# A change to a kernel

A Trainium2 kernel in Tile. Each change is traced through the code before it is run; then its result is given, and at the end why.

## The inputs

From the reference program:

~~~python
D_MODEL = 1024
BATCH = 1
SEQ = 2048
DEPTH = 2
N_A_LAYERS = DEPTH // 2
N_B_LAYERS = DEPTH - N_A_LAYERS
CHUNK = 128
A_EXPAND = 2
A_WIDTH = A_EXPAND * D_MODEL
A_GROUPS = 16
A_GROUP_DIM = A_WIDTH // A_GROUPS
HEAD_DIM = 64
N_Q_HEADS = D_MODEL // HEAD_DIM
N_KV_HEADS = max(1, N_Q_HEADS // 8)
Q_PER_KV = N_Q_HEADS // N_KV_HEADS
B_WIDTH = N_Q_HEADS * HEAD_DIM
KV_WIDTH = N_KV_HEADS * HEAD_DIM
WINDOW = 128
ROPE_THETA = 10000.0
EPS = 1e-5
kernel_name = "yoco_gmlp_swa_sink_hybrid"
_drawn_inputs = setup_inputs
def setup_inputs(seed: int = 0) -> dict:
    key = jax.random.key(seed)
    ks = jax.random.split(key, 20)
    f32 = jnp.float32
    nrm = lambda k, shp, sc: jax.random.normal(k, shp, f32) * sc
    return {
        "x": nrm(ks[0], (BATCH, SEQ, D_MODEL), 1.0),
        "a_norm_g": 1.0 + nrm(ks[1], (N_A_LAYERS, D_MODEL), 0.02),
        "a_w_in": nrm(ks[2], (N_A_LAYERS, D_MODEL, 3 * A_WIDTH), D_MODEL ** -0.5),
        "a_ln_g": 1.0 + nrm(ks[3], (N_A_LAYERS, A_WIDTH), 0.02),
        "a_ln_b": nrm(ks[4], (N_A_LAYERS, A_WIDTH), 0.02),
        "a_ws": nrm(ks[5], (N_A_LAYERS, A_GROUPS, CHUNK, CHUNK), 0.5 * CHUNK ** -0.5),
        "a_bs": 1.0 + nrm(ks[6], (N_A_LAYERS, A_GROUPS, CHUNK), 0.02),
        "a_w_out": nrm(ks[7], (N_A_LAYERS, A_WIDTH, D_MODEL), 0.5 * A_WIDTH ** -0.5),
        "kv_norm_g": 1.0 + nrm(ks[8], (D_MODEL,), 0.02),
        "w_kv": nrm(ks[9], (D_MODEL, 2 * KV_WIDTH), D_MODEL ** -0.5),
        "b_kv": nrm(ks[10], (2 * KV_WIDTH,), 0.02),
        "b_norm_g": 1.0 + nrm(ks[11], (N_B_LAYERS, D_MODEL), 0.02),
        "b_w_in": nrm(ks[12], (N_B_LAYERS, D_MODEL, 2 * B_WIDTH), D_MODEL ** -0.5),
        "b_bq": nrm(ks[13], (N_B_LAYERS, B_WIDTH), 0.02),
        "b_sinks": nrm(ks[14], (N_B_LAYERS, N_Q_HEADS), 1.0),
        "b_w_out": nrm(ks[15], (N_B_LAYERS, B_WIDTH, D_MODEL), B_WIDTH ** -0.5),
        "final_norm_g": 1.0 + nrm(ks[16], (D_MODEL,), 0.02),
    }
def setup_inputs(seed=0):
    import zlib
    import numpy as np
    out = dict(_drawn_inputs(seed))
    spreads = {}
    factors = {'a_norm_g': 5.861,
     'a_ln_g': 8.0,
     'a_ln_b': 8.0,
     'a_bs': 8.0,
     'kv_norm_g': 8.0,
     'b_kv': 4.956,
     'b_norm_g': 8.0,
     'b_bq': 8.0,
     'b_sinks': 64.0,
     'final_norm_g': 8.179}
    for name, (base, spread) in spreads.items():
        noise = np.random.default_rng([zlib.crc32(name.encode()), seed]).standard_normal(out[name].shape)
        drawn = base * np.exp(spread * noise) if base else spread * noise
        out[name] = __import__('jax').numpy.asarray(drawn.astype(out[name].dtype))
    for name, factor in factors.items():
        out[name] = (out[name] * factor).astype(out[name].dtype)
    return out
~~~

## The kernel

This version passes the check below. Parts that the changes do not touch are left out, as marked.

~~~python
import heapq
from collections import deque
from contextlib import ExitStack
import numpy as np
import concourse.bass as bass
import concourse.tile as tile
from concourse import mybir
from concourse._compat import with_exitstack
from concourse.masks import make_identity
F32 = mybir.dt.float32
F32R = mybir.dt.float32r
I32 = mybir.dt.int32
AF = mybir.ActivationFunctionType
ALU = mybir.AluOpType
P = 128
S = 2048
D = 1024
KD = D // P
TB = 512
NB = S // TB
# ... lines 21 to 26 stand in the diff
EPS = 1e-5
# ... lines 28 to 44 stand in the diff
T_PV = 3
K_T = 5
# ... lines 47 to 67 stand in the diff
            nc.sync.dma_start(dst, src)
            return
        with tc.issue_after(chain[0]):
            chain[0] = nc.sync.dma_start(dst, src).ins
    def slot(dt=F32):
        return gen.tile([P, TB], dt, name="s", tag="s")
    def bank():
        return psum.tile([P, 512], F32, name="ps", tag="ps")
    ident = glob.tile([P, P], F32, name="ident")
    make_identity(nc, ident)
    ident_r = glob.tile([P, P], F32R, name="ident_r")
    V.tensor_copy(ident_r, ident)
    ones = glob.tile([P, P], F32, name="ones")
    V.memset(ones, 1.0)
# ... lines 82 to 84 left out
    V.tensor_copy(ones_r, ones)
# ... lines 86 to 88 left out
    V.memset(neghalf, -0.5)
    warm = glob.tile([P, 1], F32, name="warm")
    A.activation(warm, neghalf, AF.Square)
    g_sb = glob.tile([P, 4, KD], F32, name="g_sb")
    chain[0] = nc.sync.dma_start(g_sb, gains).ins
    a_g, kv_g, b_g, f_g = (g_sb[:, i, :] for i in range(4))
    def split(hi, lo, src, lo_eng=None):
        A.copy(hi, src)
        (lo_eng or V).tensor_tensor(lo, src, hi.bitcast(F32), ALU.subtract)
    def mm3(ps, ah, al, bh, bl, first, last):
# ... lines 99 to 104 stand in the diff
        heapq.heappush(events, (when, len(seq), fn))
        seq.append(0)
    seq = []
    def after(n, fn):
        at(now[0] + n, fn)
    def half():
        now[0] += 1
        while events and events[0][0] <= now[0]:
# ... lines 113 to 119 stand in the diff
            if kind == "k" and j == 0:
                order += wkvD
            elif kind == "q" and j == 0:
                order += wqgD[2 * i:2 * i + 2]
            elif kind == "g":
                order.append(wqgD[8 + 2 * i + j])
        order += [wbo[i] for i in range(8)]
    ready = deque()
    wraw = [None]
    pos = [0]
    def fetch():
        if pos[0] >= len(order):
            return
        src = order[pos[0]]
        pos[0] += 1
        w = wpool.tile([P, 2048], F32R, name="w")
        wh, wl = w[:, :1024], w[:, 1024:]
        if src.shape[-1] == 2048:
            G.dma_start(w, src)
        else:
            raw = wraw[0].tile([P, 1024], F32, name="w_raw", bufs=W_RAW_BUFS)
            load(raw, src)
            split(wh, wl, raw)
        ready.append((wh, wl))
    def weights():
        while len(ready) < LOOKAHEAD:
            if pos[0] >= len(order):
                break
            fetch()
        return ready.popleft()
    def sumsq_step(acc, src, eng=G):
        sq = slot()
        A.activation(sq, src, AF.Square)
        if acc is None:
            return sq
        eng.tensor_tensor(acc, acc, sq, ALU.add)
        return acc
    def by_token(mean, n):
        dg = slot()[:, :n * P].rearrange("p (c t) -> p c t", c=n)
        idb = ident[:, None, :].broadcast_to([P, n, P])
        V.tensor_tensor(dg, mean.rearrange("p (c t) -> p c t", c=n), idb, ALU.mult)
        m4 = sm.tile([P, n], F32, name="m4")
        V.tensor_reduce(m4, dg, mybir.AxisListType.X, ALU.add)
        V.tensor_scalar(m4, m4, EPS, None, ALU.add)
        r4 = sm.tile([P, n], F32, name="r4")
        G.tensor_tensor(r4, m4, neghalf.broadcast_to([P, n]), ALU.pow)
        return r4, dg, idb
    def rnorm(acc, done, wait=RN1, wait2=RN2, on_r4=None):
        ah, al = slot(F32R), slot(F32R)
        split(ah, al, acc, G)
        def first():
            ps = bank()
            PE.matmul(ps, inv_r, ah, start=True, stop=False)
            PE.matmul(ps, inv_r, al, start=False, stop=True)
            r4, _, idb = by_token(ps, TT)
            if on_r4:
                on_r4(r4)
            parts = []
            r4h = sm.tile([P, TT], F32R, name="r4h")
            V.tensor_copy(r4h, r4)
            r4l = sm.tile([P, TT], F32, name="r4l")
            V.tensor_tensor(r4l, r4, r4h.bitcast(F32), ALU.subtract)
            for z in (r4h.bitcast(F32), r4l):
                d = slot(F32R)
                V.tensor_tensor(d.rearrange("p (c t) -> p c t", c=TT), idb,
                                z[:, :, None].broadcast_to([P, TT, P]), ALU.mult)
                parts.append(d)
            def second():
                ps2 = bank()
                PE.matmul(ps2, ones_r, parts[0], start=True, stop=False)
                PE.matmul(ps2, ones_r, parts[1], start=False, stop=True)
                r = slot()
                A.copy(r, ps2)
                done(r)
            after(wait2, second)
        after(wait, first)
    def proj(xh, xl):
        wh, wl = weights()
        ps = bank()
        for k in range(KD):
            ks = slice(k * P, (k + 1) * P)
            mm3(ps, wh[:, ks], wl[:, ks], xh[k], xl[k], k == 0, k == KD - 1)
# ... lines 202 to 207 stand in the diff
            if not box:
                r = slot()
                nc.sync.dma_start(r, rD[b])
                box.append(r)
# ... lines 212 to 238 stand in the diff
            return t
        def stat_steps(b, done):
            acc = [None]
            def step(k):
                acc[0] = sumsq_step(acc[0], load_x(b, k))
# ... lines 244 to 264 stand in the diff
        pre_jobs += [(wqg[i], wqgD[i], b_g, 8) for i in range(8, 16)]
        def prescale():
            if not pre_jobs:
                return
# ... lines 269 to 282 stand in the diff
                pss = [bank() for _ in range(TT)]
                for u in range(4):
                    wh, wl = weights()
                    wh = wh.rearrange("p (k n) -> p k n", k=2)
                    wl = wl.rearrange("p (k n) -> p k n", k=2)
                    for t in range(TT):
                        for k2 in range(2):
                            k = 2 * u + k2
                            ts = slice(t * P, (t + 1) * P)
                            mm3(pss[t], xh[k][:, ts], xl[k][:, ts], wh[:, k2, :], wl[:, k2, :], k == 0, k == KD - 1)
                        if t % 2:
# ... lines 294 to 305 stand in the diff
                ve = sm.tile([P, 1], F32, name="ve")
                V.tensor_scalar(ve, mv[:, 1:2], EPS, None, ALU.add)
                rs = sm.tile([P, 1], F32, name="rs")
                G.tensor_tensor(rs, ve, neghalf, ALU.pow)
# ... lines 310 to 331 stand in the diff
                xr = slot()
                nc.sync.dma_start(xr, xT[b, n])
                ps = bank()
                for c in range(NJ):
                    if c % 8 == 0:
                        wh, wl = weights()
                    cs = slice((c % 8) * P, (c % 8 + 1) * P)
                    mm3(ps, wh[:, cs], wl[:, cs], yh[c], yl[c], c == 0, c == NJ - 1)
                    if c % 4 == 3:
                        half()
                V.tensor_tensor(xr, ps, xr, ALU.add)
                G.dma_start(hD[b][n], xr)
                acc = sumsq_step(acc, xr)
# ... lines 345 to 351 stand in the diff
                fetch()
            h, l = slot(F32R), slot(F32R)
            A.activation(h, raws[k], AF.Copy, scale=a_g[:, k:k + 1])
            V.scalar_tensor_tensor(l, raws[k], a_g[:, k:k + 1], h.bitcast(F32), ALU.mult, ALU.subtract)
# ... lines 356 to 363 stand in the diff
            if k == KD - 1:
                rnorm(box[0], first_xn, 8 - now[0], 4, r4.append)
        for k in range(KD):
# ... lines 367 to 393 stand in the diff
                hn0 = ([], [])
                for k, f in enumerate(hn_steps(0, *hn0)):
                    after(k + 4, f)
            outproj_a(b, yh, yl)
    bc = ctx.enter_context(tc.tile_pool(name="bc", bufs=1))
    qp = ctx.enter_context(tc.tile_pool(name="qp", bufs=2))
    wraw[0] = ctx.enter_context(tc.tile_pool(name="raw", bufs=W_RAW_BUFS))
    msk = bc.tile([P, 3, P], F32, name="msk")
    nc.sync.dma_start(msk, masks)
    bq_sb = bc.tile([P, D], F32, name="bq_sb")
    nc.sync.dma_start(bq_sb, bq.partition_broadcast(P))
    bkv_sb = bc.tile([P, 256], F32, name="bkv_sb")
    nc.sync.dma_start(bkv_sb, bkv.partition_broadcast(P))
    sink_sb = bc.tile([P, 16], F32, name="sink_sb")
    nc.sync.dma_start(sink_sb, sinks.partition_broadcast(P))
# ... lines 409 to 412 left out
    def rope(src, nh, t0, nt, tab):
        cs = tab[:, 0, t0:t0 + nt, None, :].broadcast_to([P, nt, nh, HD])
        sn = tab[:, 1, t0:t0 + nt, None, :].broadcast_to([P, nt, nh, HD])
        n = nt * nh * HD
        a, bb = slot()[:, :n], slot()[:, :n]
        av, bv = (z.rearrange("p (t h d) -> p t h d", t=nt, h=nh) for z in (a, bb))
        V.tensor_tensor(av, src, cs, ALU.mult)
        V.tensor_tensor(bv, src, sn, ALU.mult)
        a2, b2 = (z.rearrange("p (n f d) -> p n f d", f=2, d=32) for z in (a, bb))
        V.tensor_tensor(a2[:, :, 0, :], a2[:, :, 0, :], b2[:, :, 1, :], ALU.subtract)
        V.tensor_tensor(a2[:, :, 1, :], a2[:, :, 1, :], b2[:, :, 0, :], ALU.add)
        return a
    def natural(ps, t2, t, w2, hh, hl):
        for k in range(KD):
            wh, wl = w2[k // 4]
            ks = slice((k % 4) * 256, (k % 4 + 1) * 256)
            ts = slice(t * P, (t + 1) * P)
            mm3(ps[:, t2 * 256:(t2 + 1) * 256], hh[k][:, ts], hl[k][:, ts], wh[:, ks], wl[:, ks], k == 0, k == KD - 1)
        half()
    def kv_piece(b, tp, w2, hh, hl, tab):
        if not w2:
            w2.extend([weights(), weights()])
        ps = bank()
        for t2 in range(2):
            natural(ps, t2, 2 * tp + t2, w2, hh, hl)
# ... lines 438 to 445 left out
        for t2 in range(2):
            sl = (c0 + t2) % RING
            ks = slot(F32R).rearrange("p (h s r d) -> p h s r d", h=2, s=2, r=2)
            src = kr[:, t2, :, None, :].broadcast_to([P, 2, 2, HD])
            A.copy(ks[:, :, 0], src)
            V.tensor_tensor(ks[:, :, 1], src, ks[:, :, 0].bitcast(F32), ALU.subtract)
            kss.append(ks)
            vsrc = kv3[:, t2, P:2 * P].rearrange("p (h d) -> p h d", h=2)
            A.copy(vst[:, sl, :, 0, :], vsrc)
            A.copy(vst[:, sl, :, 2, :], vsrc)
            V.tensor_tensor(vst[:, sl, :, 1, :], vsrc, vst[:, sl, :, 0, :].bitcast(F32), ALU.subtract)
        def turn():
            for t2 in range(2):
                sl = (c0 + t2) % RING
                pst = bank().bitcast(F32R)
                for i in range(4):
                    PE.transpose(pst[:, i * P:(i + 1) * P], kss[t2][:, i // 2, i % 2].rearrange("p r d -> p (r d)"),
                                 ident_r)
                A.copy(kst[:, :, :, sl, :], pst.bitcast(F32).rearrange("p (h s k) -> p h s k", h=2, s=2))
        after(K_T, turn)
    def q_piece(b, q, tp, w2, hh, hl, qT, tab):
        if not w2:
            w2.extend([weights(), weights()])
        ps = bank()
        for t2 in range(2):
            natural(ps, t2, 2 * tp + t2, w2, hh, hl)
        qs = slot()
        V.tensor_tensor(qs.rearrange("p (t n) -> p t n", t=2), ps.rearrange("p (t n) -> p t n", t=2),
                        bq_sb[:, None, q * 256:(q + 1) * 256].broadcast_to([P, 2, 256]), ALU.add)
        qr = rope(qs.rearrange("p (t h d) -> p t h d", t=2, h=4), 4, 2 * tp, 2, tab)
        qr = qr.rearrange("p (t h d) -> p t h d", t=2, h=4)
        sts = []
        for t2 in range(2):
            st = slot(F32R).rearrange("p (h s d) -> p h s d", h=4, s=2)
            A.copy(st[:, :, 0, :], qr[:, t2])
            V.tensor_tensor(st[:, :, 1, :], qr[:, t2], st[:, :, 0, :].bitcast(F32), ALU.subtract)
            sts.append(st)
        def turn():
            for t2 in range(2):
                pst = bank().bitcast(F32R)
                for h in range(4):
                    PE.transpose(pst[:, h * P:(h + 1) * P], sts[t2][:, h].rearrange("p s d -> p (s d)"), ident_r)
                t = slot(F32R)
# ... lines 489 to 496 stand in the diff
        ic = int(cur != 0)
        band = slice(0, RING, RING - 1) if cur == 0 else slice(prv, cur + 1)
        kv = q // 2
        mx = sm.tile([P, 4], F32, name="mx")
        den = sm.tile([P, 4], F32, name="den")
        pn = slot()
        pss = []
        for par in range(2):
            ps = bank()
            for i in range(2):
# ... lines 507 to 509 left out
                PE.matmul(o, lq, kst[:, kv, 0, band, :], start=True, stop=False)
                PE.matmul(o, lq, kst[:, kv, 1, band, :], start=False, stop=True)
            s4 = ps.rearrange("p (i a k) -> p i a k", i=2, a=2)
            own, sel = s4[:, :, ic, :], s4[:, :, 1 - ic, :]
            if c == 0:
                V.copy_predicated(sel, msk[:, 1, None, :].broadcast_to([P, 2, P]).bitcast(I32),
                                  msk[:, 2, None, :].broadcast_to([P, 2, P]))
            V.copy_predicated(sel, msk[:, 0, None, :].broadcast_to([P, 2, P]).bitcast(I32), own)
            V.tensor_reduce(mx[:, 2 * par:2 * par + 2], sel, mybir.AxisListType.X, ALU.max)
            pss.append(sel)
        sk = sink_sb[:, 4 * q:4 * q + 4]
        m = sm.tile([P, 4], F32, name="m")
        V.scalar_tensor_tensor(m, mx, SC, sk, ALU.mult, ALU.max)
        nm = sm.tile([P, 4], F32, name="nm")
        V.tensor_scalar(nm, m, -1.0, None, ALU.mult)
        es = sm.tile([P, 4], F32, name="es")
        V.tensor_tensor(es, sk, m, ALU.subtract)
        for i in range(4):
            A.activation(pn[:, i * P:(i + 1) * P], pss[i // 2][:, i % 2, :], AF.Exp, bias=nm[:, i:i + 1], scale=SC,
                         accum_out=den[:, i:i + 1])
        A.activation(es, es, AF.Exp)
        V.tensor_tensor(den, den, es, ALU.add)
        rd = sm.tile([P, 4], F32, name="rd")
        V.reciprocal(rd, den)
        p4 = pn.rearrange("p (h k) -> p h k", h=4)
        G.tensor_tensor(p4, p4, rd[:, :, None].broadcast_to([P, 4, P]), ALU.mult)
        return pn, (cur, prv)
    def turn_p(pn):
        ps = bank()
        for i in range(4):
            PE.transpose(ps[:, i * P:(i + 1) * P], pn[:, i * P:(i + 1) * P], ident)
        h_, l_ = slot(), slot()
        A.activation(h_.bitcast(F32R), ps, AF.Copy)
        V.tensor_tensor(l_, ps, h_, ALU.subtract)
        pT = []
        for sign, base in ((1, 0), (-1, -1)):
            for x in (h_, l_):
                y = slot(F32R)
                G.affine_select(out=y.rearrange("p (h q) -> p h q", h=4), in_=x.rearrange("p (h q) -> p h q", h=4),
                                pattern=[[0, 4], [sign, P]], base=base, channel_multiplier=-sign,
                                compare_op=ALU.is_ge, fill=0.0)
                pT.append(y)
        return [pT[:2], pT[2:]]
    def values(q, t, pT, halves, o):
        kv = q // 2
        po = bank()
        for par in range(2):
            n = 0
            for ck in range(2):
                w = vst[:, halves[ck], kv, par:par + 2, :].rearrange("p r d -> p (r d)")
                for x in pT[ck]:
                    PE.matmul(po[:, par * 256:(par + 1) * 256], w, x[:, par * 256:(par + 1) * 256],
                              start=n == 0, stop=n == 3)
                    n += 1
        ov = o[:, :, t * P:(t + 1) * P]
        pe, pod = (po[:, i * 256:(i + 1) * 256].rearrange("p (i q) -> p i q", i=2) for i in range(2))
        A.copy(ov[0:64], pe[64:128])
        A.copy(ov[64:128], pod[0:64])
# ... lines 568 to 577 stand in the diff
    def outproj_b(b, yh, yl):
        hf, acc = [], [None]
        last = b + 1 == NB
        def finish(n, ps):
            t = slot()
            nc.sync.dma_start(t, hD[b][n])
            V.tensor_tensor(t, ps, t, ALU.add)
            hf.append(t)
            acc[0] = sumsq_step(acc[0], t, V)
            if last:
                A.activation(t, t, AF.Copy, scale=f_g[:, n:n + 1])
        pss = [bank() for _ in range(4)]
        for u in range(4):
            wh, wl = weights()
            for n in range(4):
                for c2 in range(2):
                    c = 2 * u + c2
                    cs = slice(c2 * 512 + n * P, c2 * 512 + (n + 1) * P)
                    mm3(pss[n], wh[:, cs], wl[:, cs], yh[c], yl[c], c == 0, c == KD - 1)
                if n % 2:
                    half()
        for n in range(4):
            finish(n, pss[n])
        if not last:
            for n in range(4, KD):
                finish(n, proj(yh, yl))
            def done(r):
                for n in range(KD):
                    V.scalar_tensor_tensor(hf[n], hf[n], f_g[:, n:n + 1], r, ALU.mult, ALU.mult)
                    nc.sync.dma_start(out[n * P:(n + 1) * P, b * TB:(b + 1) * TB], hf[n])
            rnorm(acc[0], done)
            return
        ws = [weights() for _ in range(4)]
        for n in range(4, KD):
            t = slot()
            nc.sync.dma_start(t, hD[b][n])
            hf.append(t)
        def tail_norm(hs):
            box = []
            def first():
                ps = bank()
                PE.matmul(ps[:, :256], inv_d, acc[0][:, hs], start=True, stop=True)
                r4, dg, idb = by_token(ps[:, :256], 2)
# ... lines 621 to 635 left out
        for th in range(2):
            hs = slice(th * 256, (th + 1) * 256)
            for n in range(4, KD):
                wh, wl = ws[n - 4]
                ps = bank()[:, :256]
                for c in range(KD):
                    cs = slice(c * P, (c + 1) * P)
# ... lines 643 to 650 left out
            first, second, third = tail_norm(hs)
# ... lines 652 to 655 left out
            else:
                first()
# ... lines 658 to 660 left out
    for b in range(NB):
        tab = slot().rearrange("p (a t d) -> p a t d", a=2, t=TT)
        nc.sync.dma_start(tab, rot[b])
        hh, hl = hn0
        qT, yh, yl = {}, {}, {}
        os_, sgs = {}, {}
# ... lines 667 to 669 left out
        def finish_quad(q, done=halves_done, os_=os_, sgs=sgs, yh=yh, yl=yl):
            done[q] += 1
            if done[q] == 2:
                gated(q, os_[q], sgs[q], yh, yl)
        def attend(i, b=b, qT=qT, os_=os_, finish_quad=finish_quad):
            q, t = divmod(i, TT)
            if t == 0:
                os_[q] = qp.tile([P, 2, TB], F32, name="o")
            sp, halves = scores(b, q, t, qT)
            def second():
                pT = turn_p(sp)
                def third():
                    values(q, t, pT, halves, os_[q])
                    if t == TT - 1:
                        finish_quad(q)
                after(T_PV, third)
            after(S_T, second)
        for i in range(16):
            at(h0 + ATT[i], lambda i=i, f=attend: f(i))
        if b + 1 < NB:
            hn0 = ([], [])
            for k, f in enumerate(hn_steps(b + 1, *hn0)):
                at(h0 + HN0 + k, f)
        for p in PIECES:
            kind, i, j = p[0], int(p[1]), int(p[2])
            if kind == "k":
                kv_piece(b, j, kvw, hh, hl, tab)
            elif kind == "q":
# ... lines 698 to 705 stand in the diff
    while events:
        half()
def _layout(i):
    f = lambda n: np.asarray(i[n], np.float32) if np.asarray(i[n]).dtype == np.float32 else np.asarray(i[n])
    c = np.ascontiguousarray
    x = f("x")[0]
    w_in, w_out = f("a_w_in")[0], f("a_w_out")[0]
    bw_in, bw_out = f("b_w_in")[0], f("b_w_out")[0]
    w_kv = f("w_kv")
    a = {}
# ... lines 716 to 722 stand in the diff
    wg = c(bw_in[:, D:].reshape(KD, P, KD, P).transpose(2, 1, 0, 3)).reshape(8, P, 1024)
    a["wqg"] = np.concatenate([wq, wg])
    wo1 = c(bw_out[:, :512].reshape(4, 2, P, 512).transpose(0, 2, 1, 3)).reshape(4, P, 1024)
    wo2 = c(bw_out[:, 512:].reshape(KD, P, 4, P).transpose(2, 1, 0, 3)).reshape(4, P, 1024)
    a["wbo"] = np.concatenate([wo1, wo2])
    a["wsT"] = c(f("a_ws")[0].transpose(2, 0, 1))
    a["bs"] = c(f("a_bs")[0].reshape(-1))
    gains = np.stack([f("a_norm_g")[0], f("kv_norm_g"), f("b_norm_g")[0], f("final_norm_g")])
    a["gains"] = c(gains.reshape(4, KD, P).transpose(2, 0, 1))
    a["lngb"] = c(np.stack([f("a_ln_g")[0], f("a_ln_b")[0]]).reshape(2, NJ, P).transpose(2, 0, 1))
    a["bq"] = c(f("b_bq")[0])
    a["bkv"] = c(f("b_kv"))
    a["sinks"] = c(f("b_sinks")[0].reshape(4, 2, 2).transpose(0, 2, 1)).reshape(16)
    inv = np.power(np.float32(10000.0), -np.arange(0, HD, 2, dtype=np.float32) / np.float32(HD)).astype(np.float32)
    ang = np.arange(S, dtype=np.float32)[:, None] * inv[None, :]
    cs = np.stack([np.cos(ang), np.sin(ang)], axis=1).astype(np.float32)
    cs = np.concatenate([cs, cs], axis=-1)
    a["rot"] = c(cs.reshape(NB, TT, P, 2, HD).transpose(0, 2, 3, 1, 4))
    qi, kj = np.arange(P)[:, None], np.arange(P)[None, :]
# ... lines 742 to 748 stand in the diff
    nc = _bacc.Bacc("TRN2", target_bir_lowering=False, num_devices=1)
    args = [nc.dram_tensor(f"in_{n}", arrays[n].shape, F32, kind="ExternalInput").ap() for n in _INS]
    args.append(nc.dram_tensor("out_T", (D, S), F32, kind="ExternalOutput").ap())
    with tile.TileContext(nc) as tc:
        trunk(tc, *args)
    return nc
def kernel(**inputs):
    from concourse.bass_utils import run_bass_kernel_spmd as _run
    arrays = _layout(inputs)
    nc = build(arrays)
    r = _run(nc, [{f"in_{n}": arrays[n] for n in _INS}], core_ids=[0])
    return np.ascontiguousarray(r.results[0]["out_T"].T).reshape(1, S, D)
~~~

## The check

Each version is built for the chip and then run in the instruction-level simulator with its race detector on. The run must end, and the outputs must be finite and agree with the reference within bounds. A version can fail by a data race, a semaphore race, a deadlock, NaN or inf, wrong values, a read of memory that it has not written, or a refusal by the build. The simulator fills memory that was never written with NaN and refuses most reads of bytes that still belong to an earlier tile. Tile gives a tile its slot at its first write; tiles of one tag take their slots in the order in which the code first writes them, while other ready work may be reordered; a deadlock over slots is found when the kernel is built. The race detector takes semaphore waits and drains, with what follows from them, as order. Queue order serves between TensorE's matmuls and transposes, except in the row-tile case below; on another engine it does not order a compute instruction's write after an earlier compute instruction's read, whatever the distance. It also counts as data races, when nothing orders them, two engines on one PSUM bank and 32-partition quadrant, reads included; two matmuls from different row tiles of one tiling mode into one bank and quadrant; and two Pool instructions in which different Q7 cores both read or both write the same 16 partitions, the cores being counted from each operand's start partition. A wait on an engine's compute instruction covers its earlier compute instructions. Most reads of SBUF or PSUM bytes last written under another tensor's name are refused, padding included.

## Change 1, to the kernel above

~~~diff
--- before.py
+++ after.py
@@ -21,6 +21,8 @@
 TT = TB // P
 AW = 2048
 NJ = AW // P
+NP = NJ // 2
+TH = TB // 2
 NQ = 4
 HD = 64
 RING = 6
@@ -28,17 +30,20 @@
 SC = HD ** -0.5
 NEG = -3.0e38
 W_RAW_BUFS = 2
-W_BUFS = 4
+W_BUFS = 3
 LOOKAHEAD = 3
-GEN_BUFS = 39
+GEN_BUFS = 44
 RN1 = 4
 RN2 = 5
 ST0 = 1
 TAIL1 = 3
 TAIL2 = 4
 TAIL_POOL = ()
-GATE_ENG = 'V'
 FIRST_W = (0, 2, 5)
+STEPS = ("11", "12", "s2", "s1", "s3", "s4", "22")
+PLAIN = ("11", "12", "22")
+X21, X22, T1, T2, T3, T4, X11, X12 = range(8)
+XOF = {"11": X11, "12": X21, "s2": T2, "s1": T1, "s3": T3, "s4": X22, "22": T4}
 PIECES = "k00 k01 q00 q01 g00 q10 q11 g01 q20 q21 g10 q30 q31 g11 g20 g21 g30 g31".split()
 ATT = [11, 12, 14, 15, 18, 20, 20, 22, 23, 26, 28, 28, 29, 31, 33, 35]
 S_T = 4
@@ -47,21 +52,25 @@
 Q_T = 3
 HN0 = 35
 @with_exitstack
-def trunk(ctx: ExitStack, tc: tile.TileContext, xT, wv, wug, wao, wkv, wqg, wbo, wsT, bs, gains, lngb,
+def trunk(ctx: ExitStack, tc: tile.TileContext, xT, wv, wuq, wao, wkv, wqg, wbo, wsT, bs, gains, lngb,
           bq, bkv, sinks, rot, masks, out):
     nc = tc.nc
     V, A, G, PE = nc.vector, nc.scalar, nc.gpsimd, nc.tensor
     glob = ctx.enter_context(tc.tile_pool(name="glob", bufs=1))
     wpool = ctx.enter_context(tc.tile_pool(name="wpool", bufs=W_BUFS))
-    xpool = ctx.enter_context(tc.tile_pool(name="xpool", bufs=8))
     gen = ctx.enter_context(tc.tile_pool(name="gen", bufs=GEN_BUFS))
     sm = ctx.enter_context(tc.tile_pool(name="sm", bufs=6))
+    xpool = ctx.enter_context(tc.tile_pool(name="xpool", bufs=3))
     psum = ctx.enter_context(tc.tile_pool(name="psum", bufs=8, space=bass.MemoryType.PSUM))
     dram = ctx.enter_context(tc.tile_pool(name="dram", bufs=1, space=bass.MemoryType.DRAM))
     hD = [[dram.tile([P, TB], F32, name=f"h{b}_{k}", tag=f"h{b}_{k}") for k in range(KD)] for b in range(NB)]
     rD = [dram.tile([P, TB], F32, name=f"r{b}", tag=f"r{b}") for b in range(NB)]
     wbD = [dram.tile([P, 2048], F32, name=f"wb{i}", tag=f"wb{i}") for i in range(18)]
     wkvD, wqgD = wbD[:2], wbD[2:]
+    suD = [[dram.tile([P, 1024], F32, name=f"su{p}_{i}", tag=f"su{p}_{i}") for i in range(4)] for p in range(NP)]
+    svD = [[[dram.tile([P, 1024], F32, name=f"sv{g}_{h}_{i}", tag=f"sv{g}_{h}_{i}") for i in range(4)]
+            for h in range(2)] for g in range(2)]
+    wscD = [dram.tile([P, 512], F32, name=f"wsc{p}", tag=f"wsc{p}") for p in range(NP)]
     chain = [None]
     def load(dst, src):
         if chain[0] is None:
@@ -99,6 +108,10 @@
         PE.matmul(ps, ah, bh, start=first, stop=False)
         PE.matmul(ps, ah, bl, start=False, stop=False)
         PE.matmul(ps, al, bh, start=False, stop=last)
+    def mm3c(ps, ah, al, bh, bl, first):
+        PE.matmul(ps, ah, bh, start=first, stop=False, skip_group_check=True)
+        PE.matmul(ps, ah, bl, start=False, stop=False, skip_group_check=True)
+        PE.matmul(ps, al, bh, start=False, stop=True, skip_group_check=True)
     now = [0]
     events = []
     def at(when, fn):
@@ -113,7 +126,20 @@
             heapq.heappop(events)[2]()
     order = []
     for b in range(NB):
-        order += [wv[i] for i in range(16)] + [wug[i] for i in range(32)] + [wao[i] for i in range(16)]
+        if b == 0:
+            order += [wv[i] for i in range(16)]
+        else:
+            for g in range(2):
+                c1, c2 = 8 * g, 8 * g + 4
+                for n in STEPS:
+                    for h in range(2):
+                        order.append({"11": wv[c1 + h], "12": wv[c1 + 2 + h], "22": wv[c2 + 2 + h]}[n]
+                                     if n in PLAIN else svD[g][h][int(n[1]) - 1])
+        for p in range(NP):
+            for n in STEPS:
+                order.append(wuq[p, PLAIN.index(n)] if n in PLAIN[:2] else wuq[p, 3] if n == "22" else
+                             suD[p][int(n[1]) - 1])
+        order += [wao[i] for i in range(16)]
     for b in range(NB):
         for p in PIECES:
             kind, i, j = p[0], int(p[1]), int(p[2])
@@ -202,6 +228,8 @@
             if k % 4 == 3:
                 half()
         return ps
+    def xpair(pool=xpool):
+        return [pool.tile([P, 7 * TH], F32R, name=n) for n in ("x_hi", "x_lo")]
     def hn_steps(b, hh, hl):
         box = []
         def step(k):
@@ -212,27 +240,43 @@
             raw = slot()
             nc.sync.dma_start(raw, hD[b][k])
             V.tensor_tensor(raw, raw, box[0], ALU.mult)
-            h = xpool.tile([P, TB], F32R, name="x_hi")
-            l = xpool.tile([P, TB], F32R, name="x_lo")
+            if k % 3 == 0:
+                box[1:] = xpair()
+            h, l = (z[:, (k % 3) * TB:(k % 3 + 1) * TB] for z in box[1:])
             split(h, l, raw)
             hh.append(h)
             hl.append(l)
         return [lambda k=k: step(k) for k in range(KD)]
     with ExitStack() as actx:
         ac = actx.enter_context(tc.tile_pool(name="ac", bufs=1))
-        pre = actx.enter_context(tc.tile_pool(name="pre", bufs=1))
-        wraw[0] = pre
-        ws_sb = ac.tile([P, NJ, P], F32, name="ws_sb")
+        pre = []
+        xlast = actx.enter_context(tc.tile_pool(name="xlast", bufs=1))
+        wraw[0] = actx.enter_context(tc.tile_pool(name="wr", bufs=W_RAW_BUFS))
         lngb_sb = ac.tile([P, 2, NJ], F32, name="lngb_sb")
         ln_g, ln_b = lngb_sb[:, 0, :], lngb_sb[:, 1, :]
-        cb = ac.tile([P, NJ, P], F32, name="cb")
+        wsm = []
         def load_consts():
-            load(ws_sb, wsT)
-            G.affine_select(out=ws_sb, in_=ws_sb, pattern=[[0, NJ], [1, P]], base=0, channel_multiplier=-1,
-                            compare_op=ALU.is_ge, fill=0.0)
             load(lngb_sb, lngb)
-            load(cb.rearrange("p j t -> p (j t)"), bs.partition_broadcast(P))
+            for q in range(4):
+                w, c = slot(), slot()
+                load(w.rearrange("p (j t) -> p j t", j=4), wsT[:, 4 * q:4 * q + 4, :])
+                G.affine_select(out=w.rearrange("p (j t) -> p j t", j=4), in_=w.rearrange("p (j t) -> p j t", j=4),
+                                pattern=[[0, 4], [1, P]], base=0, channel_multiplier=-1,
+                                compare_op=ALU.is_ge, fill=0.0)
+                load(c, bs[q * 512:(q + 1) * 512].partition_broadcast(P))
+                wsm.append((w, c))
             chain[0] = None
+        def make_cb():
+            for q in range(4):
+                w, c = wsm[q]
+                ps = bank()
+                PE.matmul(ps, ones, w, start=True, stop=True)
+                for i in range(4):
+                    ts, j = slice(i * P, (i + 1) * P), 4 * q + i
+                    V.scalar_tensor_tensor(c[:, ts], ps[:, ts], ln_b[:, j:j + 1], c[:, ts], ALU.mult, ALU.add)
+                for i in range(2):
+                    nc.sync.dma_start(wscD[2 * q + i][:, :256], w[:, i * 256:(i + 1) * 256])
+                    nc.sync.dma_start(wscD[2 * q + i][:, 256:], c[:, i * 256:(i + 1) * 256])
         def load_x(b, k):
             t = slot()
             load(t, xT[b, k])
@@ -244,21 +288,37 @@
                 if k == KD - 1:
                     rnorm(acc[0], done)
             return [lambda k=k: step(k) for k in range(KD)]
-        def xn_step(k, xr, r, xh, xl):
-            V.scalar_tensor_tensor(xr, xr, a_g[:, k:k + 1], r, ALU.mult, ALU.mult)
-            h = xpool.tile([P, TB], F32R, name="x_hi")
-            l = xpool.tile([P, TB], F32R, name="x_lo")
-            split(h, l, xr)
-            xh.append(h)
-            xl.append(l)
-        def make_cb():
-            for q in range(4):
-                ps = bank()
-                PE.matmul(ps, ones, ws_sb[:, 4 * q:4 * q + 4, :], start=True, stop=True)
-                for i in range(4):
-                    j = 4 * q + i
-                    V.scalar_tensor_tensor(cb[:, j, :], ps[:, i * P:(i + 1) * P], ln_b[:, j:j + 1], cb[:, j, :],
-                                           ALU.mult, ALU.add)
+        def xn_step(k, x1, x2, r, xs):
+            for x, n in ((x1, k), (x2, k + 4)):
+                V.scalar_tensor_tensor(x, x, a_g[:, n:n + 1], r, ALU.mult, ALU.mult)
+            ta, tb = slot(), slot()
+            a11, a12, a21, a22 = x1[:, :TH], x1[:, TH:], x2[:, :TH], x2[:, TH:]
+            V.tensor_tensor(ta[:, :TH], a12, a11, ALU.subtract)
+            V.tensor_tensor(ta[:, TH:], a22, ta[:, :TH], ALU.subtract)
+            V.tensor_tensor(tb[:, :TH], a22, a12, ALU.subtract)
+            V.tensor_tensor(tb[:, TH:], a21, ta[:, TH:], ALU.subtract)
+            h, l = xpair(xlast if k == 3 else xpool)
+            for i, z in enumerate((x2, ta, tb, x1[:, :TH])):
+                zs = slice(i * TB, i * TB + z.shape[-1])
+                split(h[:, zs], l[:, zs], z)
+            xs.append((h, l))
+        sum_jobs = [([wuq[p, i] for i in range(4)], suD[p]) for p in range(NP)]
+        sum_jobs += [([wv[8 * g + h], wv[8 * g + 2 + h], wv[8 * g + 4 + h], wv[8 * g + 6 + h]], svD[g][h])
+                     for g in range(2) for h in range(2)]
+        def weight_sums(pool):
+            src, dst = sum_jobs.pop(0)
+            a11, a12, a21, a22 = (pool.tile([P, 1024], F32, name=f"qa{i}") for i in range(4))
+            for t, i in ((a21, 2), (a22, 3), (a11, 0), (a12, 1)):
+                nc.gpsimd.dma_start(t, src[i])
+            s1 = pool.tile([P, 1024], F32, name="qs")
+            G.tensor_tensor(s1, a21, a22, ALU.add)
+            G.dma_start(dst[0], s1)
+            G.tensor_tensor(a22, s1, a11, ALU.subtract)
+            G.dma_start(dst[1], a22)
+            G.tensor_tensor(a21, a11, a21, ALU.subtract)
+            G.dma_start(dst[2], a21)
+            G.tensor_tensor(a12, a12, a22, ALU.subtract)
+            G.dma_start(dst[3], a12)
         last = [None]
         pre_jobs = [(wkv[i], wkvD[i], kv_g[:, 4 * i:4 * i + 4], 4) for i in range(2)]
         pre_jobs += [(wqg[i], wqgD[i], b_g[:, 4 * (i % 2):4 * (i % 2) + 4], 4) for i in range(8)]
@@ -269,14 +329,14 @@
             with tc.issue_after(last[0]):
                 prescale_job(*pre_jobs.pop(0))
         def prescale_job(src, dst, g, nk):
-            w = pre.tile([P, 1024], F32, name="pw")
+            w = pre[0].tile([P, 1024], F32, name="pw")
             G.dma_start(w, src)
             w3 = w.rearrange("p (k n) -> p k n", k=nk)
             G.tensor_tensor(w3, w3, g[:, :, None].broadcast_to([P, nk, 1024 // nk]), ALU.mult)
-            hl = pre.tile([P, 2048], F32R, name="phl")
+            hl = pre[0].tile([P, 2048], F32R, name="phl")
             split(hl[:, :1024], hl[:, 1024:], w, G)
             G.dma_start(dst, hl.bitcast(F32))
-        def vphase(xh, xl, r4=None):
+        def vphase(xh, xl, r4):
             vt = [[None] * 4 for _ in range(TT)]
             st = [sm.tile([P, 4, 6], F32, name="bst", bufs=8) for _ in range(TT)]
             for cbk in range(4):
@@ -294,12 +354,11 @@
                             half()
                 for t in range(TT):
                     v = slot()
-                    if r4 is None:
-                        A.copy(v, pss[t])
-                    else:
-                        A.activation(v, pss[t], AF.Copy, scale=r4[0][:, t:t + 1])
+                    A.activation(v, pss[t], AF.Copy, scale=r4[0][:, t:t + 1])
                     V.bn_stats(st[t][:, cbk, :], v)
                     vt[t][cbk] = v
+            return layer_norm(vt, st)
+        def layer_norm(vt, st):
             for t in range(TT):
                 mv = sm.tile([P, 2], F32, name="mv")
                 V.bn_aggr(mv, st[t])
@@ -310,22 +369,103 @@
                 for cbk in range(4):
                     V.tensor_scalar(vt[t][cbk], vt[t][cbk], mv[:, 0:1], rs, ALU.subtract, ALU.mult)
             return vt
-        def gate(j, vt, psu, psg, yh, yl):
-            sg = slot()
-            A.activation(sg, psg, AF.Silu)
-            psm = bank()
-            for t in range(TT):
-                PE.matmul(psm[:, t * P:(t + 1) * P], vt[t][j // 4][:, (j % 4) * P:(j % 4 + 1) * P], ws_sb[:, j, :],
-                          start=True, stop=True)
-            sv = slot()
-            V.scalar_tensor_tensor(sv.rearrange("p (c t) -> p c t", c=TT), psm.rearrange("p (c t) -> p c t", c=TT),
-                                   ln_g[:, j:j + 1], cb[:, j, None, :].broadcast_to([P, TT, P]), ALU.mult, ALU.add)
-            V.tensor_tensor(sv, psu, sv, ALU.mult)
-            last[0] = G.tensor_tensor(sv, sv, sg, ALU.mult).ins
-            h, l = slot(F32R), slot(F32R)
-            split(h, l, sv)
-            yh.append(h)
-            yl.append(l)
+        def chain_of(product, width, done):
+            a = [bank() for _ in range(width)]
+            keep = lambda banks: [keep_one(ps) for ps in banks]
+            def keep_one(ps):
+                t = slot()
+                A.copy(t, ps)
+                return t
+            product(a, "11", True)
+            p1 = keep(a)
+            c = [bank() for _ in range(width)]
+            product(c, "12", True)
+            done(11, c, p1)
+            product(a, "s2", False)
+            u2 = keep(a)
+            c = [bank() for _ in range(width)]
+            product(c, "s1", True)
+            p5 = keep(c)
+            product(a, "s3", False)
+            done(22, a, p5)
+            product(c, "s4", False)
+            done(12, c, u2)
+            product(a, "22", False)
+            done(21, a, None)
+        def vphase_fast(xs):
+            vt = [[None] * 4 for _ in range(TT)]
+            st = [sm.tile([P, 4, 6], F32, name="bst", bufs=8) for _ in range(TT)]
+            for g in range(2):
+                def product(banks, n, first):
+                    for h in range(2):
+                        wh, wl = (z.rearrange("p (k n) -> p k n", k=2) for z in weights())
+                        for i in range(2):
+                            ts = slice(XOF[n] * TH + i * P, XOF[n] * TH + (i + 1) * P)
+                            for k2 in range(2):
+                                xh, xl = xs[2 * h + k2]
+                                mm3c(banks[i], xh[:, ts], xl[:, ts], wh[:, k2, :], wl[:, k2, :],
+                                     first and h == 0 and k2 == 0)
+                        half()
+                def done(quarter, banks, old):
+                    col, tok = 2 * g + quarter // 10 - 1, 2 * (quarter % 10 - 1)
+                    for i in range(2):
+                        if old:
+                            v = old[i]
+                            V.tensor_tensor(v, banks[i], v, ALU.add)
+                        else:
+                            v = slot()
+                            A.copy(v, banks[i])
+                        V.bn_stats(st[tok + i][:, col, :], v)
+                        vt[tok + i][col] = v
+                chain_of(product, 2, done)
+            return layer_norm(vt, st)
+        def ug_pair(p, xs, pend):
+            us, sgs = [slot(), slot()], [slot(), slot()]
+            def product(banks, n, first):
+                wh, wl = weights()
+                xo = slice(XOF[n] * TH, (XOF[n] + 1) * TH)
+                for jj in range(2):
+                    for k in range(4):
+                        cs = slice((4 * jj + k) * P, (4 * jj + k + 1) * P)
+                        mm3c(banks[0][:, jj * TH:(jj + 1) * TH], wh[:, cs], wl[:, cs], xs[k][0][:, xo], xs[k][1][:, xo],
+                             first and jj == 0 and k == 0)
+                half()
+                if n == "12" and pend:
+                    gate(*pend)
+            def done(quarter, banks, old):
+                hs = slice(TH, TB) if quarter % 10 == 2 else slice(0, TH)
+                ps = banks[0]
+                if quarter == 22:
+                    V.tensor_tensor(old[0], ps, old[0], ALU.add)
+                    ps = old[0]
+                for jj in range(2):
+                    js = slice(jj * TH, (jj + 1) * TH)
+                    if quarter < 20:
+                        V.tensor_tensor(us[jj][:, hs], ps[:, js], old[0][:, js], ALU.add)
+                    else:
+                        A.activation(sgs[jj][:, hs], ps[:, js], AF.Silu)
+            chain_of(product, 1, done)
+            return us, sgs
+        def gate(p, vt, us, sgs, yh, yl):
+            wc = ac.tile([P, 512], F32, name="wc", bufs=2)
+            nc.sync.dma_start(wc, wscD[p])
+            for jj in range(2):
+                j = 2 * p + jj
+                psm = bank()
+                for t in range(TT):
+                    PE.matmul(psm[:, t * P:(t + 1) * P], vt[t][j // 4][:, (j % 4) * P:(j % 4 + 1) * P],
+                              wc[:, jj * P:(jj + 1) * P], start=True, stop=True)
+                sv = slot()
+                V.scalar_tensor_tensor(sv.rearrange("p (c t) -> p c t", c=TT), psm.rearrange("p (c t) -> p c t", c=TT),
+                                       ln_g[:, j:j + 1],
+                                       wc[:, None, (2 + jj) * P:(3 + jj) * P].broadcast_to([P, TT, P]),
+                                       ALU.mult, ALU.add)
+                V.tensor_tensor(sv, us[jj], sv, ALU.mult)
+                last[0] = G.tensor_tensor(sv, sv, sgs[jj], ALU.mult).ins
+                h, l = slot(F32R), slot(F32R)
+                split(h, l, sv)
+                yh.append(h)
+                yl.append(l)
         def outproj_a(b, yh, yl):
             acc = None
             for n in range(KD):
@@ -345,7 +485,7 @@
             rnorm(acc, lambda r: G.dma_start(rD[b], r))
         got = []
         raws, fh, fl, acc = [], [], [], None
-        xh, xl, r4 = [], [], []
+        xs, r4 = [], []
         for k in range(KD):
             raws.append(load_x(0, k))
             if k in FIRST_W:
@@ -356,8 +496,8 @@
             fh.append(h)
             fl.append(l)
         def first_xn(r):
-            for k in range(KD):
-                after(2 * k, lambda k=k: xn_step(k, raws[k], r, xh, xl))
+            for k in range(4):
+                after(4 * k, lambda k=k: xn_step(k, raws[k], raws[k + 4], r, xs))
         box = [None]
         def first_stat(k):
             box[0] = sumsq_step(box[0], raws[k])
@@ -367,27 +507,32 @@
             after(ST0 + k * 5 // KD, lambda k=k: first_stat(k))
         after(10, load_consts)
         after(18, make_cb)
+        b0 = ExitStack()
+        sums = b0.enter_context(tc.tile_pool(name="sums", bufs=1))
+        for i in range(len(sum_jobs)):
+            after(2 + 4 * i, lambda: weight_sums(sums))
         for b in range(NB):
-            vt = vphase(xh, xl) if b else vphase(fh, fl, r4)
+            vt = vphase_fast(xs) if b else vphase(fh, fl, r4)
             yh, yl = [], []
             pend = None
-            for j in range(NJ):
-                psu = proj(xh, xl)
-                if pend:
-                    gate(*pend)
-                psg = proj(xh, xl)
-                pend = (j, vt, psu, psg, yh, yl)
-                if j % 2 == 1:
+            for p in range(NP):
+                pend = (p, vt, *ug_pair(p, xs, pend), yh, yl)
+                if b:
                     prescale()
-                if b + 1 < NB and j == 6:
+                if b + 1 < NB and p == 3:
                     for k, f in enumerate(stat_steps(b + 1, got.append)):
                         after(2 * k, f)
             gate(*pend)
+            if b == 0:
+                while sum_jobs:
+                    half()
+                b0.close()
+                pre.append(actx.enter_context(tc.tile_pool(name="pre", bufs=1)))
             if b + 1 < NB:
-                xh, xl = [], []
+                xs = []
                 r = got.pop()
-                for k in range(KD):
-                    after(2 * k + 1, lambda k=k, b=b, r=r, xh=xh, xl=xl: xn_step(k, load_x(b + 1, k), r, xh, xl))
+                for k in range(4):
+                    after(4 * k + 2, lambda k=k, b=b, r=r, xs=xs: xn_step(k, load_x(b + 1, k), load_x(b + 1, k + 4), r, xs))
             else:
                 while pre_jobs:
                     prescale()
@@ -489,8 +634,9 @@
                 A.copy(t, pst.bitcast(F32))
                 qT[4 * q + 2 * tp + t2] = t
         after(Q_T, turn)
-    def g_piece(i, sg, hh, hl):
-        A.copy(sg[:, i, :], proj(hh, hl))
+    def g_piece(sg, hh, hl):
+        sg.append(slot())
+        A.copy(sg[-1], proj(hh, hl))
     def scores(b, q, t, qT):
         c = b * TT + t
         cur, prv = c % RING, (c - 1) % RING
@@ -568,10 +714,9 @@
         V.tensor_tensor(ov[0:64], pe[0:64], ov[0:64], ALU.add)
         V.tensor_tensor(ov[64:128], pod[64:128], ov[64:128], ALU.add)
     def gated(q, o, sg, yh, yl):
-        A.activation(sg, sg, AF.Silu)
-        YE = {'V': V, 'G': G}[GATE_ENG]
-        YE.tensor_tensor(o, o, sg, ALU.mult)
         for i in range(2):
+            A.activation(sg[i], sg[i], AF.Silu)
+            V.tensor_tensor(o[:, i, :], o[:, i, :], sg[i], ALU.mult)
             h, l = slot(F32R), slot(F32R)
             split(h, l, o[:, i, :])
             yh[2 * q + i], yl[2 * q + i] = h, l
@@ -698,8 +843,8 @@
                 q_piece(b, i, j, qw[i], hh, hl, qT, tab)
             else:
                 if j == 0:
-                    sgs[i] = qp.tile([P, 2, TB], F32, name="sg")
-                g_piece(j, sgs[i], hh, hl)
+                    sgs[i] = []
+                g_piece(sgs[i], hh, hl)
                 if j == 1:
                     finish_quad(i)
         outproj_b(b, yh, yl)
@@ -716,7 +861,7 @@
     a["xT"] = c(x.reshape(NB, TB, KD, P).transpose(0, 2, 3, 1))
     a["wv"] = c(w_in[:, AW:2 * AW].reshape(4, 2, P, 4, 512).transpose(3, 0, 2, 1, 4)).reshape(16, P, 1024)
     ug = np.stack([w_in[:, :AW], w_in[:, 2 * AW:]])
-    a["wug"] = c(ug.reshape(2, KD, P, NJ, P).transpose(3, 0, 2, 1, 4)).reshape(32, P, 1024)
+    a["wuq"] = c(ug.reshape(2, 2, 4, P, NP, 2, P).transpose(4, 0, 1, 3, 5, 2, 6)).reshape(NP, 4, P, 1024)
     a["wao"] = c(w_out.reshape(2, 8, P, KD, P).transpose(3, 0, 2, 1, 4)).reshape(16, P, 1024)
     a["wkv"] = c(w_kv.reshape(2, 4, P, 256).transpose(0, 2, 1, 3)).reshape(2, P, 1024)
     wq = c(bw_in[:, :D].reshape(2, 4, P, 4, 256).transpose(3, 0, 2, 1, 4)).reshape(8, P, 1024)
@@ -742,7 +887,7 @@
     a["masks"] = c(np.stack([kj <= qi, kj > qi, np.zeros((P, P))], axis=1).astype(np.float32))
     a["masks"][:, 2] = NEG
     return a
-_INS = ["xT", "wv", "wug", "wao", "wkv", "wqg", "wbo", "wsT", "bs", "gains", "lngb", "bq", "bkv", "sinks",
+_INS = ["xT", "wv", "wuq", "wao", "wkv", "wqg", "wbo", "wsT", "bs", "gains", "lngb", "bq", "bkv", "sinks",
         "rot", "masks"]
 def build(arrays):
     import concourse.bacc as _bacc
~~~

### Trace

1. The diff, in order:
   - Constants: `W_BUFS` goes 4→3 with `LOOKAHEAD` still 3, `GEN_BUFS` 39→44. `STEPS`, `XOF`, `NP`, `TH` are new.
   - Pools: `xpool` 8→3 buffers, now holding [P,1792] pairs. DRAM tiles `suD`, `svD`, `wscD` are new.
   - `mm3c`: matmul triples with the group check skipped.
   - `order`: weight sequence for seven products.
   - `hn_steps`: three k per `x_hi`/`x_lo` pair.
   - Phase A pools: `xlast`, `wr`, later `pre`, and `sums`. `load_consts` and `make_cb` use gen slots and `wscD`.
   - `xn_step`, `weight_sums`, `chain_of`, `vphase_fast`, `ug_pair`, `gate`: new arithmetic.
   - Main loop: weight-sum events, 8 pairs, `pre` opened after b=0.
   - Phase B: `sg` moves from `qp` to gen slots.
   - Host: `wuq` replaces `wug`.

2. Algebra. Is the seven-product scheme right? `weight_sums` makes s1=a21+a22, s2=s1-a11, s3=a11-a21, s4=a12-s2. `xn_step` makes T1=a12-a11, T2=a22-T1, T3=a22-a12, and `tb[:, TH:]`=a21-T2, the negated T4. In `chain_of`, bank a holds P1, then P1+P6, then +P7. Bank c holds P2, and a new c holds P5, then P5+P3. The results are 11=P1+P2, 22=a+P5, 12=c+u2, 21=a+W22·(a21-T2). These are the four blocks of the product, so it closes.

3. Indices. The split places x2 at columns 0..511, ta at 512..1023, tb at 1024..1535 and a11 at 1536..1791. `XOF` gives X11=6, so 6·256=1536, ending at 1792, the tile width. `wuq[p,i]` has i=2·(u or g)+K half, so "12" is 1 and "22" is 3. For g=1, h=1, "22" reads `wv[8+4+2+1]`=`wv[15]`, column block 3 and k 6,7, matching `xs[2]`, `xs[3]` with k+4. These match.

4. PSUM bits. In `ug_pair` only jj=0, k=0 has start. Does jj=1 then add to stale data? The start clears the bits of the whole 2 KiB bank in the quadrants written (the Trainium skill, PSUM page), so the first jj=1 matmul overwrites and later ones add. A partial sum read by `keep` is followed by start=False matmuls, and ScalarE reads do not alter the bits. Tile orders those reads against the next write. Live banks peak near 2+2+2 in `vphase_fast`, under 8.

5. DRAM reads before writes. Sum jobs fire at halves 2, 6, ..., 46. The eight `suD` jobs end at half 30. `vphase` runs 4·4·2=32 halves, and the first `suD` item is order index 18, requested only around the end of that phase. `svD` jobs end at half 46, and block 0 pairs run 8·7=56 more halves before `svD` is needed. `wscD` is written at half 18 and read in `gate` after 32. Each writer is traced first.

6. gen slots. Near half 16: fh/fl 16, raws 6, vt 8, constants 8, r 1, temporaries 2, so 41. At an `outproj_a` stretch before the last block's: yh/yl 32, xr, acc, square, r, x1, x2, ta, tb, so 40. Both are under 44.

7. SBUF in phase A, block 0: gen 44·2048=90112; wpool 3·8192=24576; xpool 3·2·7168=43008; xlast 14336; wr 8192; sums 5·4096=20480; ac 128+4096=4224. Sum 204928. glob is about 3264 with the omitted [P,P] constants counted at 512 each, and sm about 3264. That gives 211456 against about 212,800 usable. It fits narrowly, with the omitted lines the only uncertainty. Phase B is smaller, about 208.8 KB. No refusal follows from the printed lines.

8. xpool in phase B. The new pair 0 is emitted at half 35, inside the last g piece after its k=3. Old pair 0 covers k 0..2, whose last reads are already traced and need nothing from the new pair. The pair for k=3 is first written at half 38, after all reads. No cycle here.

9. wpool with three slots, ordinary use. `vphase`, `ug_pair` and `outproj_a` hold one tile at a time. kv and q pieces hold two, plus one for a g piece: at most three, with lookahead tiles merely waiting for earlier ones to end. These tiles are released in first-write order, so nothing circular appears.

10. wpool at the end. For b=3, `outproj_b` runs `ws = [weights() for _ in range(4)]`. Each entry is a full tile from `wpool.tile([P, 2048], F32R, name="w")`. The use is `for th in range(2): ... for n in range(4, KD): wh, wl = ws[n - 4]`. For th=0 the tiles are read as ws[0], ws[1], ws[2], ws[3]; th=1 reads all four again. Thus ws[0] has its last reader at th=1, n=4.
   - With `W_BUFS = 4` all four are resident.
   - With 3, ws[0..2] fill the pool and ws[3] gets a slot only after ws[0], ws[1] or ws[2] is released, each of which needs th=1 reads.
   - The th=0, n=7 products need ws[3].

11. Could the scheduler move th=1, n=4 ahead of th=0, n=7 and free ws[0]? Both write a fresh `bank()`, tag "ps". Tiles of a tag are first written in code order, so the th=1, n=4 bank cannot get its first write before the th=0, n=7 bank does. That write waits for ws[3], ws[3] waits for the release of ws[0], and that release waits for th=1, n=4. The omitted body lines do not change the printed loop order or the reads of `ws[n - 4]`. The cycle closes.

12. Weighing. The product algebra, the written bits, the DRAM writer order and the gen count all hold, and the SBUF sum fits by about 1.3 KB. The four simultaneously live weight tiles against three slots are certain on every schedule, and slot cycles are found at build, before any simulation. The forecast is a deadlock over `wpool` slots in the final block's `outproj_b`.

Verdict before the run: it deadlocks (chance of passing: 6 in 100).

### Result

The version deadlocked.

~~~text
DeadlockException: Deadlock detected!
Tile w_23591 (needed by I-23594, InstTensorCopy from kernel.py::105) is waiting for a slot of tag 'w' (without tag= or offset=, a tile's tag is its name) of pool 'wpool' (bufs=3); all of that tag's slots are held by w_23476, w_23530, w_23586.
If the tiles on a line above must be live at the same time, raise bufs= for their tag or give some of them another tag.
  line 903, in kernel: nc = build(arrays)
  line 897, in build: with tile.TileContext(nc) as tc:
~~~

## Trying a fix

Steps 10 and 11 found this fault: `w_23591` is the tile behind `ws[3]`, and the three holders `w_23476`, `w_23530`, `w_23586` fill the `bufs=3` set by `W_BUFS`. A fourth home is needed; another 8192 bytes overrun step 7's total, whereas `xpool` is idle by then.

~~~diff
--- before.py
+++ after.py
@@ -159,6 +159,9 @@
         src = order[pos[0]]
         pos[0] += 1
-        w = wpool.tile([P, 2048], F32R, name="w")
-        wh, wl = w[:, :1024], w[:, 1024:]
+        if pos[0] == len(order):
+            wh, wl = (z[:, :1024] for z in xpair())
+        else:
+            w = wpool.tile([P, 2048], F32R, name="w")
+            wh, wl = w[:, :1024], w[:, 1024:]
         if src.shape[-1] == 2048:
             G.dma_start(w, src)
~~~

The last entry of `order` is `wbo[7]`, 1024 wide, fetched after every block 3 projection is traced. Its halves take one `x_hi`/`x_lo` pair, released by matmuls that need nothing from it, so three `w` slots serve `ws[0]` to `ws[2]`. No space is added, and only the 1024 written columns are read. The remaining risk is a simulation fault that the deadlock hid, such as wrong values from the seven products. Chance of passing: 82 in 100.

The patched version passed the check.

The run confirms that four homes for the tail weights break the cycle and that no second fault stops this check; it was not run on a chip, and it does not prove the space totals resting on left-out lines. The patch cures the fault with `W_BUFS = 3` and the whole change kept, in pool space already reserved. Only the written columns can be read through `wh` and `wl`, since both are cut to `[:, :1024]`. The fetch follows the block 3 projections that read the `xpool` tiles; the output products of the `th` loop are traced after it.

## Why change 1 failed

The four tiles in `ws` need a slot each, because both passes write `ps` banks, and tiles of one tag are first written in code order: the scheduler cannot start th=1 early to free one. That rule is the check's stated one. Before the change, `W_BUFS = 4` equalled the four entries of `ws`, so all stayed resident across both passes of `th`; `LOOKAHEAD` gave no such protection.

On a chip. The build stops while the instructions are being ordered, so no program exists and nothing reaches a chip.

The trace in hindsight. Steps 10 and 11 decided it. Step 9 counts too high: "plus one for a g piece: at most three". In `PIECES` each pair such as `q10 q11` stands together, so no g piece falls between its two uses, and the most needed at once is two. Its conclusion holds for those pieces. Step 7's sum of 204928 recounts correctly, but its glob and phase B figures rest partly on left-out lines. The failing build left the algebra, bank bits and DRAM order unsettled; the patched version keeps them unaltered and got through the check.

To carry over. When a change lowers a pool's `bufs`, find every place where several tiles of that tag must be live at once, such as a list that a second outer pass rereads, and compare their number with the new count.
